# A change to a kernel

A Trainium2 kernel in Tile. Each change is traced through the code before it is run; then its result is given, and at the end why.

## The inputs

From the reference program:

~~~python
D_MODEL = 2048
BATCH = 1
SEQ = 256
DEPTH = 1
MEM_LEN = 256
MIX_W = D_MODEL
LRU_W = MIX_W // 4
LRU_BLOCKS = 4
LRU_CONV = 4
LRU_C = 8.0
ML_W = 3 * MIX_W // 8
ML_HEADS = 4
ML_DH = ML_W // ML_HEADS
ML_QKV_BLOCK = 4
ML_CONV = 4
ML_CHUNK = 128
MO_W = MIX_W - LRU_W - ML_W
MO_HEADS = 6
MO_DH = MO_W // MO_HEADS
MOBA_BLOCK = 256
MOBA_TOPK = 3
MOBA_Q_CHUNK = 16
XA_HEADS = 4
XA_DH = 128
XA_W = XA_HEADS * XA_DH
RMS_EPS = 1e-6
LN_EPS = 1e-5
NEG_INF = -1e30
SPLIT_SIZES = (LRU_W, LRU_W, ML_W, ML_W, ML_W, ML_HEADS, ML_HEADS, MO_W, MO_W, MO_W, MO_W)
IN_COLS = sum(SPLIT_SIZES)
SPLIT_POINTS = tuple(int(v) for v in np.cumsum(SPLIT_SIZES)[:-1])
kernel_name = "hybrid_lru_mlstm_moba_block"
~~~

The reference program's inputs, by name, type and shape:

~~~text
x: float32 [1, 256, 2048]
mem: float32 [1, 256, 2048]
mix_norm_g: float32 [1, 2048]
w_in: float32 [1, 2048, 6408]
lru_conv_w: float32 [1, 4, 512]
lru_conv_b: float32 [1, 512]
lru_wa: float32 [1, 4, 128, 128]
lru_ba: float32 [1, 512]
lru_wx: float32 [1, 4, 128, 128]
lru_bx: float32 [1, 512]
lru_lambda: float32 [1, 512]
ml_conv_w: float32 [1, 4, 768]
ml_conv_b: float32 [1, 768]
ml_wq: float32 [1, 192, 4, 4]
ml_wk: float32 [1, 192, 4, 4]
ml_wv: float32 [1, 192, 4, 4]
ml_bi: float32 [1, 4]
ml_bf: float32 [1, 4]
ml_norm_g: float32 [1, 768]
w_out: float32 [1, 2048, 2048]
xa_norm_g: float32 [1, 2048]
mem_norm_g: float32 [1, 2048]
xa_wq: float32 [1, 2048, 512]
xa_wkv: float32 [1, 2048, 1024]
xa_wo: float32 [1, 512, 2048]
final_norm_g: float32 [2048]
~~~

## The kernel

This version passes the check below.

~~~python
from collections import deque
from contextlib import ExitStack
import concourse.bass as bass
import concourse.tile as tile
from concourse import mybir
from concourse._compat import with_exitstack
from concourse.masks import make_identity
F32 = mybir.dt.float32
F32R = mybir.dt.float32r
AF = mybir.ActivationFunctionType
OP = mybir.AluOpType
AX = mybir.AxisListType
PSUM = bass.MemoryType.PSUM
T = 256
D = 2048
NK = D // 128
ML_DH = 192
RMS_EPS = 1e-6
LN_EPS = 1e-5
SLOPES = [0.25, 0.0625, 0.015625, 0.00390625, 0.5, 0.125]
DH_SCALE = 128 ** -0.5
ML_SCALE = ML_DH ** -0.5
O_LX, O_LZ, O_U, O_O, O_Z, O_IF, O_Q, O_K, O_V, O_MZ = (
    0, 512, 1024, 1792, 2560, 3328, 3336, 4104, 4872, 5640)
def _cols(*starts):
    return [(s, 128) for s in starts]
def _t(off, *tiles):
    return [off + 128 * i for i in tiles]
GROUPS = [
    ("lx", "w_in", "W", "x", _cols(*_t(O_LX, 0, 1, 2, 3))),
    ("u0", "w_in", "W", "x", _cols(*_t(O_U, 0, 1, 2, 3))),
    ("u1", "w_in", "W", "x", _cols(*_t(O_U, 4, 5), *_t(O_LZ, 0, 1))),
    ("o0", "w_in", "X", "x", [(O_O, 384), (O_IF, 8)]),
    ("o1", "w_in", "X", "x", [(O_O + 384, 384)]),
    ("q0", "w_in", "W", "x", _cols(*_t(O_LZ, 2, 3), *_t(O_Q, 0, 1))),
    ("q1", "w_in", "W", "x", _cols(*_t(O_Q, 2, 3, 4, 5))),
    ("k0", "w_in", "W", "x", _cols(*_t(O_K, 0, 1, 2, 3))),
    ("k1", "w_in", "W", "x", _cols(*_t(O_K, 4, 5), *_t(O_Z, 0, 1))),
    ("v0", "w_in", "X", "x", [(O_V, 384)]),
    ("v1", "w_in", "X", "x", [(O_V + 384, 384)]),
    ("z0", "w_in", "W", "x", _cols(*_t(O_Z, 2, 3, 4, 5))),
    ("z1", "w_in", "W", "x", _cols(*_t(O_MZ, 0, 1, 2, 3))),
    ("z2", "w_in", "W", "x", _cols(*_t(O_MZ, 4, 5))),
    ("out0", "w_out", "X", "y", [(0, 512)]),
    ("out1", "w_out", "X", "y", [(512, 512)]),
    ("out2", "w_out", "X", "y", [(1024, 512)]),
    ("out3", "w_out", "X", "y", [(1536, 512)]),
    ("ck", "xa_wkv", "W", "m", _cols(0, 128, 256, 384)),
    ("cq", "xa_wq", "X", "h", [(0, 512)]),
    ("cv", "xa_wkv", "X", "m", [(512, 512)]),
    ("wo0", "xa_wo", "X", "c", [(0, 512)]),
    ("wo1", "xa_wo", "X", "c", [(512, 512)]),
    ("wo2", "xa_wo", "X", "c", [(1024, 512)]),
    ("wo3", "xa_wo", "X", "c", [(1536, 512)]),
]
VEC = [("mix_g", 16), ("xa_g", 16), ("mem_g", 16), ("cw", 16), ("cb", 4), ("ba", 4), ("bx", 4),
       ("lam", 4), ("mcw", 24), ("mcb", 6), ("ng", 6), ("wq", 24), ("wk", 24), ("wv", 24), ("bif", 8)]
VO = {}
_n = 0
for _name, _w in VEC:
    VO[_name] = _n
    _n += _w
NV = _n
def _chunks():
    out, off = [], 0
    for g, (name, mat, kind, act, cols) in enumerate(GROUPS):
        n = sum(c for _, c in cols)
        nk = 4 if mat == "xa_wo" else NK
        for j in range(nk // 2):
            out.append((g, j, n, off))
            off += 2 * 128 * n
    return out, off
CHUNKS, WS_SIZE = _chunks()
@with_exitstack
def kernel_body(ctx: ExitStack, tc: tile.TileContext, xT, memT, x, mem, ws, vec_d, lw_d, fg_d, out):
    nc = tc.nc
    V, S, P, G = nc.vector, nc.scalar, nc.tensor, nc.gpsimd
    cst = ctx.enter_context(tc.tile_pool(name="cst", bufs=1))
    acts = ctx.enter_context(tc.tile_pool(name="acts", bufs=8))
    wraw = ctx.enter_context(tc.tile_pool(name="wraw", bufs=4))
    whl = ctx.enter_context(tc.tile_pool(name="whl", bufs=6))
    stage = ctx.enter_context(tc.tile_pool(name="stage", bufs=2))
    wk = ctx.enter_context(tc.tile_pool(name="wk", bufs=1))
    bdp = ctx.enter_context(tc.tile_pool(name="bdp", bufs=2))
    sm = ctx.enter_context(tc.tile_pool(name="sm", bufs=1))
    accp = ctx.enter_context(tc.tile_pool(name="accp", bufs=2, space=PSUM))
    psp = ctx.enter_context(tc.tile_pool(name="psp", bufs=4, space=PSUM))
    ctx.enter_context(tc.manual_schedule())
    RAW_BUFS, SPLIT_AHEAD = 4, 4
    nps = [0]
    def ps():
        nps[0] += 1
        return psp.tile([128, 512], F32, tag="ps", name=f"ps{nps[0]}")
    def big(tag, *shape):
        n = 1
        for s in shape:
            n *= s
        t = wk.tile([128, 1556], F32, tag=f"w{tag}", name=f"w{tag}")
        v = t[:, :n]
        if len(shape) == 2:
            v = v.rearrange("p (a b) -> p a b", a=shape[0])
        elif len(shape) == 3:
            v = v.rearrange("p (a b c) -> p a b c", a=shape[0], b=shape[1])
        return v
    def small(name, *shape):
        t = sm.tile([128, *shape], F32, name=name, tag=name)
        return t
    def tt(out, a, b, op):
        V.tensor_tensor(out, a, b, op)
    def stt(out, a, s, b, op0, op1):
        V.scalar_tensor_tensor(out, a, s, b, op0=op0, op1=op1)
    raw, hi_w, lo_w = {}, {}, {}
    vec = cst.tile([128, NV], F32, name="vec")
    def vc(name, i, n=1):
        return vec[:, VO[name] + i:VO[name] + i + n]
    def load(i):
        if i >= len(CHUNKS):
            return
        g, j, n, off = CHUNKS[i]
        r = wraw.tile([128, 1024], F32, tag="raw", name=f"raw{i}")
        raw[i] = r
        if i < 2:
            for kk in range(2):
                nc.sync.dma_start(r[:, kk * n:kk * n + n], bass.AP(tensor=ws.tensor, offset=ws.offset + off + kk * n,
                                                                  ap=[[2 * n, 128], [1, n]]))
            return
        nc.sync.dma_start(r[:, :2 * n], bass.AP(tensor=ws.tensor, offset=ws.offset + off,
                                                ap=[[2 * n, 128], [1, 2 * n]]))
    def split(i):
        if i >= len(CHUNKS):
            return
        g, j, n, off = CHUNKS[i]
        r = raw.pop(i)
        h = whl.tile([128, 1024], F32R, tag="wh", name=f"wh{i}")
        l = whl.tile([128, 1024], F32R, tag="wl", name=f"wl{i}")
        if i < 2:
            for kk in range(2):
                sl = slice(kk * n, (kk + 1) * n)
                S.activation(h[:, sl], r[:, sl], AF.Copy)
                tt(l[:, sl], r[:, sl], h[:, sl].bitcast(F32), OP.subtract)
        elif GROUPS[g][0] == "cq":
            for kk in range(2):
                sl = slice(kk * n, (kk + 1) * n)
                gk = vc("xa_g", 2 * j + kk)
                S.activation(h[:, sl], r[:, sl], AF.Copy, scale=gk)
                stt(l[:, sl], r[:, sl], gk, h[:, sl].bitcast(F32), OP.mult, OP.subtract)
        else:
            S.activation(h[:, :2 * n], r[:, :2 * n], AF.Copy)
            tt(l[:, :2 * n], r[:, :2 * n], h[:, :2 * n].bitcast(F32), OP.subtract)
        hi_w[i], lo_w[i] = h, l
    act_hi = {"x": [None] * 8, "y": [None] * 8, "m": [None] * 8, "h": [None] * 8, "c": [None] * 2}
    act_lo = {"x": [None] * 8, "y": [None] * 8, "m": [None] * 8, "h": [None] * 8, "c": [None] * 2}
    def act_pair(which, j):
        tag = "y" if which in "ym" else "x"
        h = acts.tile([128, 512], F32R, tag="h" + tag, name=f"ah_{which}{j}")
        l = acts.tile([128, 512], F32R, tag="l" + tag, name=f"al_{which}{j}")
        act_hi[which][j], act_lo[which][j] = h, l
        return h, l
    staged = {}
    def stage_load(which, src, j):
        if which == "x":
            if j % 3 == 0:
                staged["big"] = big(5 + j // 3, 3, 2, 256)
            t = staged["big"][:, j % 3]
        else:
            t = stage.tile([128, 2, 256], F32, tag="st", name=f"st_{which}{j}")
        staged[which, j] = t
        nc.sync.dma_start(t, src[:, 2 * j:2 * j + 2, :])
    def stage_split(which, gname, j):
        t = staged.pop((which, j))
        h, l = act_pair(which, j)
        for kk in range(2):
            sl = slice(kk * 256, kk * 256 + 256)
            gk = vc(gname, 2 * j + kk)
            S.activation(h[:, sl], t[:, kk, :], AF.Copy, scale=gk)
            stt(l[:, sl], t[:, kk, :], gk, h[:, sl].bitcast(F32), OP.mult, OP.subtract)
        return t
    def split_pair(which, j, src):
        h, l = act_pair(which, j)
        S.activation(h, src, AF.Copy)
        tt(l, src, h.bitcast(F32), OP.subtract)
    acc = {}
    def mm(i):
        g, j, n, off = CHUNKS[i]
        name, mat, kind, act, cols = GROUPS[g]
        h, l = hi_w.pop(i), lo_w.pop(i)
        if j == 0:
            acc[g] = accp.tile([128, 2, 512], F32, tag="acc", name=f"acc_{name}")
        a = acc[g]
        xh, xl = act_hi[act][j], act_lo[act][j]
        for kk in range(2):
            first = j == 0 and kk == 0
            last = j == 7 and kk == 1
            if kind == "W":
                mv_h, mv_l = xh[:, kk * 256:kk * 256 + 256], xl[:, kk * 256:kk * 256 + 256]
                for m in range(n // 128):
                    o = a[:, m // 2, (m % 2) * 256:(m % 2) * 256 + 256]
                    sl = slice(kk * n + m * 128, kk * n + m * 128 + 128)
                    P.matmul(o, h[:, sl], mv_h, start=first and m % 2 == 0, stop=False, skip_group_check=True)
                    P.matmul(o, h[:, sl], mv_l, start=False, stop=False, skip_group_check=True)
                    P.matmul(o, l[:, sl], mv_h, start=False, stop=last, skip_group_check=True)
            else:
                mh, ml = h[:, kk * n:kk * n + n], l[:, kk * n:kk * n + n]
                for t in range(2):
                    o = a[:, t, :n]
                    sl = slice(kk * 256 + t * 128, kk * 256 + t * 128 + 128)
                    P.matmul(o, xh[:, sl], mh, start=first, stop=False)
                    P.matmul(o, xh[:, sl], ml, start=False, stop=False)
                    P.matmul(o, xl[:, sl], mh, start=False, stop=last)
    nc.scalar.dma_start(vec, vec_d)
    for j in range(3):
        stage_load("x", xT, j)
        load(j)
    ident = cst.tile([128, 128], F32, name="ident")
    make_identity(nc, ident)
    ones = cst.tile([128, 256], F32, name="ones")
    V.memset(ones, 1.0)
    lw = big(9, 8, 128)
    def iota_dist(tile_ap, base):
        n = tile_ap.shape[-1]
        G.iota(tile_ap, pattern=[[-1, n]], base=base, channel_multiplier=1, allow_small_or_imprecise_dtypes=True)
        G.affine_select(tile_ap, tile_ap, pattern=[[-1, n]], compare_op=OP.is_ge, fill=1e32, base=base,
                        channel_multiplier=1)
    dmask = cst.tile([128, 32, 4], F32, name="dmask")
    bd = {}
    def expand(name):
        t = bdp.tile([128, 6, 128], F32, name=f"bd_{name}", tag="bd")
        bd[name] = t
        for c in range(6):
            G.tensor_tensor(t[:, c, :].rearrange("p (b o) -> p b o", o=4), dmask,
                            vc(name, 4 * c, 4)[:, None, :].to_broadcast([128, 32, 4]), OP.mult)
    def late_consts():
        G.memset(dmask, 1.0)
        G.affine_select(dmask, dmask, pattern=[[-4, 32], [0, 4]], compare_op=OP.is_ge, fill=0.0, base=0,
                        channel_multiplier=1)
        G.affine_select(dmask, dmask, pattern=[[4, 32], [0, 4]], compare_op=OP.is_ge, fill=0.0, base=3,
                        channel_multiplier=-1)
        expand("wq")
        expand("wk")
    half = small("half", 8)
    V.memset(half, -0.5)
    def rstd_of(out_t, ssq, n, eps):
        V.tensor_scalar(out_t, ssq, 1.0 / n, eps, op0=OP.mult, op1=OP.add)
        w = out_t.shape[-1]
        G.tensor_tensor(out_t, out_t, half[:, :w], OP.pow)
    def log1p(out_t, e, name):
        n = e.shape[-1]
        s, q, s2 = small(name + "_s", n), small(name + "_q", n), small(name + "_s2", n)
        V.tensor_scalar(q, e, 2.0, None, op0=OP.add)
        V.reciprocal(q, q)
        tt(s, e, q, OP.mult)
        tt(s2, s, s, OP.mult)
        V.tensor_scalar(q, s2, 1.0 / 15.0, None, op0=OP.mult)
        for c in (13, 11, 9, 7, 5, 3):
            stt(q, q, 1.0 / c, s2, OP.add, OP.mult)
        stt(q, q, 1.0, s, OP.add, OP.mult)
        V.tensor_scalar(out_t, q, 2.0, None, op0=OP.mult)
    sp8, nsp8 = small("sp8", 4), small("nsp8", 4)
    def softplus_lam():
        lam = vc("lam", 0, 4)
        e, m = small("sp_e", 4), small("sp_m", 4)
        stt(e, lam, -1.0, lam, OP.mult, OP.max)
        S.activation(e, e, AF.Exp, scale=-1.0)
        log1p(sp8, e, "sp")
        V.tensor_scalar(m, lam, -1.0, 0.0, op0=OP.mult, op1=OP.max)
        tt(sp8, sp8, m, OP.add)
        V.tensor_scalar(sp8, sp8, 8.0, None, op0=OP.mult)
        V.tensor_scalar(nsp8, sp8, -1.0, None, op0=OP.mult)
    rstd = {}
    rrow = {}
    sq = {}
    def square(which, t, j):
        if j == 0:
            sq[which] = small("mask", 512)
            S.activation(sq[which], t.rearrange("p a b -> p (a b)"), AF.Square)
        else:
            q = small("yt", 512)
            S.activation(q, t.rearrange("p a b -> p (a b)"), AF.Square)
            G.tensor_tensor(sq[which], sq[which], q, OP.add)
    def stats(which):
        p = ps()
        for t in range(2):
            for kk in range(2):
                P.matmul(p[:, t:t + 1], sq[which][:, kk * 256 + t * 128:kk * 256 + t * 128 + 128], ones[:, 0:1],
                         start=kk == 0, stop=kk == 1)
        r = small(f"rstd_{which}", 2)
        rstd[which] = r
        rstd_of(r, p[:, 0:2], D, RMS_EPS)
        d = small("yt", 512)[:, :256].rearrange("p (a b) -> p a b", a=2)
        for t in range(2):
            V.tensor_scalar(d[:, t, :], ident, r[:, t:t + 1], None, op0=OP.mult)
        yield
        p = ps()
        P.matmul(p[:, :256], ones[:, :128], d.rearrange("p a b -> p (a b)"), start=True, stop=True)
        rr = small("rrow", 256)
        rrow[which] = rr
        S.activation(rr, p[:, :256], AF.Copy)
    def rb(which):
        return rrow[which][:, None, :].to_broadcast([128, 2, 256])
    def bank(a, b):
        return a[:, b, :].rearrange("p (a b) -> p a b", a=2)
    L = {}
    def lru_evac(a):
        xp = big(1, 4, 259)
        L["xp"] = xp
        V.memset(xp[:, :, 0:3], 0.0)
        for b in range(2):
            tt(xp[:, 2 * b:2 * b + 2, 3:259], bank(a, b), rb("x"), OP.mult)
        yield
    def lru_core():
        xp = L["xp"]
        xc = big(2, 4, 256)
        for c in range(4):
            S.activation(xc[:, c, :], xp[:, c, 0:256], AF.Identity, scale=vc("cw", 4 * c), bias=vc("cb", c))
            for j in range(1, 4):
                stt(xc[:, c, :], xp[:, c, j:j + 256], vc("cw", 4 * c + j), xc[:, c, :], OP.mult, OP.add)
            yield
        r, ig = big(3, 4, 256), big(4, 4, 256)
        for c in range(4):
            p = ps()
            P.matmul(p[:, :256], lw[:, c, :], xc[:, c, :], start=True, stop=True)
            P.matmul(p[:, 256:], lw[:, 4 + c, :], xc[:, c, :], start=True, stop=True)
            S.activation(r[:, c, :], p[:, :256], AF.Sigmoid, bias=vc("ba", c))
            S.activation(ig[:, c, :], p[:, 256:], AF.Sigmoid, bias=vc("bx", c))
            yield
        aa, th = big(5, 4, 256), big(6, 4, 256)
        for c in range(4):
            S.activation(aa[:, c, :], r[:, c, :], AF.Exp, scale=nsp8[:, c:c + 1])
            S.activation(th[:, c, :], r[:, c, :], AF.Tanh, scale=sp8[:, c:c + 1])
            if c % 2:
                yield
        tt(r, aa, aa, OP.mult)
        yield
        stt(th, r, 1.0, th, OP.add, OP.mult)
        yield
        S.activation(th, th, AF.Sqrt)
        tt(ig, ig, xc, OP.mult)
        yield
        tt(ig, th, ig, OP.mult)
        yield
        for c in range(4):
            V.tensor_tensor_scan(r[:, c, :], aa[:, c, :], ig[:, c, :], 0.0, op0=OP.mult, op1=OP.add)
        L["h"] = r
        yield
    def silu_evac(dst, a, b):
        tt(dst, bank(a, b), rb("x"), OP.mult)
        S.activation(dst, dst, AF.Silu)
    def lru_z(a, b, c):
        if c == 0:
            L["sz"] = big(1, 4, 256)
        silu_evac(L["sz"][:, c:c + 2, :], a, b)
        yield
    def lru_y():
        for j in range(2):
            yt = small("yt", 512)
            tt(yt, L["h"][:, 2 * j:2 * j + 2, :].rearrange("p a b -> p (a b)"),
               L["sz"][:, 2 * j:2 * j + 2, :].rearrange("p a b -> p (a b)"), OP.mult)
            split_pair("y", j, yt)
            yield
    M = {}
    def u_evac(a, b, c):
        if c == 0:
            M["u"] = big(7, 6, 259)
            V.memset(M["u"][:, :, 0:3], 0.0)
        tt(M["u"][:, c:c + 2, 3:259], bank(a, b), rb("x"), OP.mult)
        yield
    def ml_conv():
        u, uc = M["u"], big(8, 6, 256)
        M["uc"] = uc
        for c in range(6):
            S.activation(uc[:, c, :], u[:, c, 0:256], AF.Identity, scale=vc("mcw", 4 * c), bias=vc("mcb", c))
            for j in range(1, 4):
                stt(uc[:, c, :], u[:, c, j:j + 256], vc("mcw", 4 * c + j), uc[:, c, :], OP.mult, OP.add)
            yield
        for c in range(0, 6, 2):
            S.activation(uc[:, c:c + 2, :], uc[:, c:c + 2, :], AF.Silu)
        yield
        yield
    def o_evac(a, part):
        if part == 0:
            M["o"] = big(9, 2, 768)
            M["if"] = small("if", 2, 8)
            for t in range(2):
                stt(M["if"][:, t, :], a[:, t, 384:392], rstd["x"][:, t:t + 1], vc("bif", 0, 8), OP.mult, OP.add)
        for t in range(2):
            S.activation(M["o"][:, t, part * 384:part * 384 + 384], a[:, t, :384], AF.Sigmoid,
                         scale=rstd["x"][:, t:t + 1])
        yield
    def ml_gates():
        iff = M["if"]
        lf, e = small("lf", 8), small("lf_e", 8)
        f = iff[:, :, 4:8]
        e3 = e.rearrange("p (a b) -> p a b", a=2)
        lf3 = lf.rearrange("p (a b) -> p a b", a=2)
        stt(e3, f, -1.0, f, OP.mult, OP.max)
        S.activation(e, e, AF.Exp, scale=-1.0)
        log1p(lf, e, "lf")
        stt(lf3, f, 0.0, lf3, OP.min, OP.subtract)
        cmask = small("mask", 512)[:, :384]
        M["mask"] = cmask
        G.memset(cmask, 0.0)
        for sl, n in ((slice(0, 256), 256), (slice(256, 384), 128)):
            G.affine_select(cmask[:, sl], cmask[:, sl], pattern=[[1, n]], compare_op=OP.is_ge, fill=-1e30, base=0,
                            channel_multiplier=-1)
        w = big(6, 6, 256)[:4]
        sel = w[:, 4:6, :].rearrange("p a (b c) -> p (a b) c", b=2)
        M["sel"] = sel
        G.memset(sel, 1.0)
        for h in range(4):
            G.affine_select(sel[:, h, :], sel[:, h, :], pattern=[[0, 128]], compare_op=OP.is_equal, fill=0.0,
                            base=-h, channel_multiplier=1)
        yield
        p = ps()
        for t in range(2):
            P.transpose(p[:4, t * 128:t * 128 + 128], lf3[:, t, :], ident)
            P.transpose(p[:4, 256 + t * 128:256 + t * 128 + 128], iff[:, t, 0:4], ident)
        cb, av, cm, ncm = (w[:, i, :] for i in range(4))
        V.tensor_tensor_scan(cb, ones[:4, :], p[:4, 0:256], 0.0, op0=OP.mult, op1=OP.add)
        tt(av, p[:4, 256:512], cb, OP.subtract)
        V.tensor_tensor_scan(cm, ones[:4, :], av, 0.0, op0=OP.mult, op1=OP.max)
        V.tensor_scalar(ncm, cm, -1.0, None, op0=OP.mult)
        tt(cb, ncm, cb, OP.subtract)
        M["ncm"] = ncm
        yield
        p = ps()
        for t in range(2):
            P.transpose(p[:, t * 8:t * 8 + 4], av[:, t * 128:t * 128 + 128], ident[:4, :4])
            P.transpose(p[:, t * 8 + 4:t * 8 + 8], cb[:, t * 128:t * 128 + 128], ident[:4, :4])
        p3 = p[:, :16].rearrange("p (a b) -> p a b", a=2)
        acol, enb = small("acol", 2, 4), small("enb", 2, 4)
        V.tensor_copy(acol, p3[:, :, 0:4])
        S.activation(enb, p3[:, :, 4:8], AF.Exp)
        M["acol"], M["enb"] = acol, enb
        yield
    def ml_qkv():
        u, uc = M["u"], M["uc"]
        qT, kT, v = big(2, 6, 256), big(5, 6, 256), big(4, 2, 4, 193)
        M["q"], M["k"], M["v"] = qT, kT, v
        V.memset(v[:, :, :, 192:193], 1.0)
        for dst, w, sc in ((qT, "wq", 1.0), (kT, "wk", ML_SCALE)):
            for c in range(0, 6, 2):
                p = ps()
                for cc in range(2):
                    P.matmul(p[:, cc * 256:cc * 256 + 256], bd[w][:, c + cc, :], uc[:, c + cc, :], start=True, stop=True)
                S.activation(dst[:, c:c + 2, :], p.rearrange("p (a b) -> p a b", a=2), AF.Copy, scale=sc)
                yield
            if w == "wq":
                expand("wv")
        for t in range(2):
            for hp in range(2):
                p = ps()
                for c in range(3):
                    P.matmul(p[:, c * 128:c * 128 + 128], u[:, 3 * hp + c, 3 + t * 128:3 + t * 128 + 128],
                             bd["wv"][:, 3 * hp + c, :], start=True, stop=True)
                S.activation(v[:, t, 2 * hp:2 * hp + 2, 0:192], p[:, :384].rearrange("p (a b) -> p a b", a=2), AF.Copy)
            yield
    FULL = [0, 2, 3, 5]
    HALF = [(1, 0), (1, 64), (4, 0), (4, 64)]
    def ml_heads():
        qT, kT, v = M["q"], M["k"], M["v"]
        acol, ncm, cmask = M["acol"], M["ncm"], M["mask"]
        hh = big(3, 2, 768)
        M["h"] = hh
        E, Sp, PT, ND = {}, {}, {}, {}
        def scores(h):
            pn = ps()
            P.matmul(pn[:, :256], M["sel"][:, h, :], ncm, start=True, stop=True)
            e = small(f"mo_l{h % 2}", 384)
            E[h] = e
            stt(e[:, :256], pn[:, :256], acol[:, 0, h:h + 1], cmask[:, :256], OP.add, OP.add)
            stt(e[:, 256:], pn[:, 128:256], acol[:, 1, h:h + 1], cmask[:, 256:], OP.add, OP.add)
            S.activation(e, e, AF.Exp)
            p = ps()
            f, (hf, b) = FULL[h], HALF[h]
            for sl, s0, j0 in ((slice(0, 256), 0, 0), (slice(256, 384), 128, 128)):
                P.matmul(p[:, sl], kT[:, f, s0:s0 + 128], qT[:, f, j0:256], start=True, stop=False)
                P.matmul(p[:, sl], kT[b:b + 64, hf, s0:s0 + 128], qT[b:b + 64, hf, j0:256], start=False, stop=True)
            tt(e, p[:, :384], e, OP.mult)
        def values(h):
            e = E[h]
            for t in range(2):
                if h % 2 == 0:
                    ND[t] = ps()
                o = ND[t][:, (h % 2) * 193:(h % 2) * 193 + 193]
                P.matmul(o, e[:, t * 128:t * 128 + 128], v[:, 0, h, :], start=True, stop=t == 0)
                if t:
                    P.matmul(o, e[:, 256:384], v[:, 1, h, :], start=False, stop=True)
        def outputs(hp):
            for t in range(2):
                nd = ND[t][:, :386].rearrange("p (a b) -> p a b", a=2)
                rd = small("ml_rd", 2)
                tt(rd, nd[:, :, 192], M["enb"][:, t, 2 * hp:2 * hp + 2], OP.max)
                stt(rd, nd[:, :, 192], -1.0, rd, OP.mult, OP.max)
                V.reciprocal(rd, rd)
                for hh_ in range(2):
                    h = 2 * hp + hh_
                    sl = slice(h * 192, h * 192 + 192)
                    stt(hh[:, t, sl], nd[:, hh_, 0:192], rd[:, hh_:hh_ + 1], M["o"][:, t, sl], OP.mult, OP.mult)
        for n in range(6):
            if n < 4:
                scores(n)
            yield
            if 1 <= n <= 4:
                values(n - 1)
            yield
            if n in (2, 4):
                outputs(n // 2 - 1)
            yield
    def ml_norm():
        hh = M["h"]
        mv, rs = small("ml_mv", 8, 2), small("ml_rs", 8)
        for t in range(2):
            for h in range(4):
                st = small("ml_st", 6)
                V.bn_stats(st, hh[:, t, h * 192:h * 192 + 192])
                V.bn_aggr(mv[:, 4 * t + h, :], st)
            yield
        V.tensor_scalar(rs, mv[:, :, 1], LN_EPS, None, op0=OP.add)
        G.tensor_tensor(rs, rs, half[:, :8], OP.pow)
        yield
        for t in range(2):
            for h in range(4):
                sl = slice(h * 192, h * 192 + 192)
                i = 4 * t + h
                V.tensor_scalar(hh[:, t, sl], hh[:, t, sl], mv[:, i, 0:1], rs[:, i:i + 1], op0=OP.subtract, op1=OP.mult)
            yield
        hT = big(5, 6, 256)
        M["hT"] = hT
        for c in range(0, 6, 2):
            p = ps()
            for cc in range(2):
                for t in range(2):
                    P.transpose(p[:, cc * 256 + t * 128:cc * 256 + t * 128 + 128],
                                hh[:, t, (c + cc) * 128:(c + cc) * 128 + 128], ident)
            for cc in range(2):
                S.activation(hT[:, c + cc, :], p[:, cc * 256:cc * 256 + 256], AF.Copy, scale=vc("ng", c + cc))
            yield
    def ml_z(a, b, c):
        if c == 0:
            M["sz"] = big(6, 6, 256)
        silu_evac(M["sz"][:, c:c + 2, :], a, b)
        yield
    def gated_y(src, sz, base):
        for j in range(3):
            yt = small("yt", 512)
            tt(yt, src[:, 2 * j:2 * j + 2, :].rearrange("p a b -> p (a b)"),
               sz[:, 2 * j:2 * j + 2, :].rearrange("p a b -> p (a b)"), OP.mult)
            split_pair("y", base + j, yt)
            yield
    B = {}
    def qk_evac(which, tag, a, b, c):
        if c == 0:
            B[which] = big(tag, 6, 256)
        tt(B[which][:, c:c + 2, :], bank(a, b), rb("x"), OP.mult)
        yield
    def v_evac(a, part):
        if part == 0:
            B["v"] = big(9, 2, 768)
        for t in range(2):
            S.activation(B["v"][:, t, part * 384:part * 384 + 384], a[:, t, :384], AF.Copy, scale=rstd["x"][:, t:t + 1])
        yield
    def mo_heads():
        q, k, v = B["q"], B["k"], B["v"]
        dist = small("mask", 512)[:, :384]
        iota_dist(dist[:, :128], 0)
        iota_dist(dist[:, 128:], 128)
        oT = big(1, 6, 256)
        B["o"] = oT
        Lg, PT = {}, {}
        def scores(h):
            p = ps()
            P.matmul(p[:, 0:128], q[:, h, 0:128], k[:, h, 0:128], start=True, stop=True)
            P.matmul(p[:, 128:384], q[:, h, 128:256], k[:, h, :], start=True, stop=True)
            l = small(f"mo_l{h % 2}", 384)
            Lg[h] = l
            stt(l, dist, -SLOPES[h] / DH_SCALE, p[:, :384], OP.mult, OP.add)
            mx, sm_ = small(f"mo_mx{h % 3}", 2), small(f"mo_sm{h % 3}", 2)
            V.reduce_max(mx[:, 0:1], l[:, 0:128], axis=AX.X)
            V.reduce_max(mx[:, 1:2], l[:, 128:384], axis=AX.X)
            V.tensor_scalar(mx, mx, -DH_SCALE, None, op0=OP.mult)
            for t, sl in ((0, slice(0, 128)), (1, slice(128, 384))):
                S.activation(l[:, sl], l[:, sl], AF.Exp, scale=DH_SCALE, bias=mx[:, t:t + 1], accum_out=sm_[:, t:t + 1])
            V.reciprocal(sm_, sm_)
            for t, sl in ((0, slice(0, 128)), (1, slice(128, 384))):
                V.tensor_scalar(l[:, sl], l[:, sl], sm_[:, t:t + 1], None, op0=OP.mult)
        def transposes(h):
            l = Lg[h]
            p = ps()
            for i in range(3):
                P.transpose(p[:, i * 128:i * 128 + 128], l[:, i * 128:i * 128 + 128], ident)
            pt = small(f"mo_p{h % 2}", 384)
            PT[h] = pt
            S.activation(pt, p[:, :384], AF.Copy)
        def values(h):
            pt = PT[h]
            p = ps()
            vs = slice(h * 128, h * 128 + 128)
            P.matmul(p[:, 0:256], v[:, 0, vs], pt[:, 0:256], start=True, stop=False, skip_group_check=True)
            P.matmul(p[:, 128:256], v[:, 1, vs], pt[:, 256:384], start=False, stop=True, skip_group_check=True)
            V.tensor_copy(oT[:, h, :], p[:, 0:256])
        for n in range(8):
            if n >= 2:
                values(n - 2)
            if 1 <= n <= 6:
                transposes(n - 1)
            if n < 6:
                scores(n)
            yield
    def mo_z(a, b, c):
        if c == 0:
            B["sz"] = big(2, 6, 256)
        silu_evac(B["sz"][:, c:c + 2, :], a, b)
        yield
    def mo_y(j0, j1):
        for j in range(j0, j1):
            yt = small("yt", 512)
            tt(yt, B["o"][:, 2 * j:2 * j + 2, :].rearrange("p a b -> p (a b)"),
               B["sz"][:, 2 * j:2 * j + 2, :].rearrange("p a b -> p (a b)"), OP.mult)
            split_pair("y", 5 + j, yt)
            yield
    X1 = {}
    XT_TAGS = (3, 4, 7, 8)
    ssq1 = small("ssq1", 2, 4)
    def x1_load(g):
        X1[g] = big(XT_TAGS[g], 2, 512)
        nc.sync.dma_start(X1[g], bass.AP(tensor=x.tensor, offset=x.offset + g * 512,
                                         ap=[[D, 128], [128 * D, 2], [1, 512]]))
        return
        yield
    def x1_evac(a, g):
        t1 = X1[g]
        for t in range(2):
            tt(t1[:, t, :], a[:, t, :], t1[:, t, :], OP.add)
            junk = small("yt", 512)
            S.activation(junk, t1[:, t, :], AF.Square, accum_out=ssq1[:, t, g:g + 1])
        yield
        for j in range(2):
            p = ps()
            for kk in range(2):
                for t in range(2):
                    P.transpose(p[:, kk * 256 + t * 128:kk * 256 + t * 128 + 128],
                                t1[:, t, (2 * j + kk) * 128:(2 * j + kk) * 128 + 128], ident)
            split_pair("h", 2 * g + j, p)
            yield
    def x1_rstd():
        r = small("rstd_1", 2)
        rstd["1"] = r
        V.reduce_sum(r, ssq1, axis=AX.X)
        rstd_of(r, r, D, RMS_EPS)
        yield
    C = {}
    def ck_evac(a):
        C["k"] = big(1, 4, 256)
        for b in range(2):
            tt(C["k"][:, 2 * b:2 * b + 2, :], bank(a, b), rb("m"), OP.mult)
        yield
    def cq_evac(a):
        q = big(2, 2, 512)
        for t in range(2):
            S.activation(q[:, t, :], a[:, t, :], AF.Copy, scale=rstd["1"][:, t:t + 1])
        yield
        qT = big(5, 2, 512)
        for t in range(2):
            p = ps()
            for h in range(4):
                P.transpose(p[:, h * 128:h * 128 + 128], q[:, t, h * 128:h * 128 + 128], ident)
            S.activation(qT[:, t, :], p, AF.Copy)
        yield
        pr = [big(6, 4, 256), big(9, 4, 256)]
        for t in range(2):
            mx, sm_ = small(f"ca_mx{t}", 4), small(f"ca_sm{t}", 4)
            for hp in range(2):
                p = ps()
                for hh_ in range(2):
                    h = 2 * hp + hh_
                    P.matmul(p[:, hh_ * 256:hh_ * 256 + 256], qT[:, t, h * 128:h * 128 + 128], C["k"][:, h, :],
                             start=True, stop=True)
                V.reduce_max(mx[:, 2 * hp:2 * hp + 2], p.rearrange("p (a b) -> p a b", a=2), axis=AX.X)
                V.tensor_scalar(mx[:, 2 * hp:2 * hp + 2], mx[:, 2 * hp:2 * hp + 2], -DH_SCALE, None, op0=OP.mult)
                for hh_ in range(2):
                    h = 2 * hp + hh_
                    S.activation(pr[t][:, h, :], p[:, hh_ * 256:hh_ * 256 + 256], AF.Exp, scale=DH_SCALE,
                                 bias=mx[:, h:h + 1], accum_out=sm_[:, h:h + 1])
            V.reciprocal(sm_, sm_)
            for h in range(4):
                V.tensor_scalar(pr[t][:, h, :], pr[t][:, h, :], sm_[:, h:h + 1], None, op0=OP.mult)
            yield
        C["pT"] = [big(2, 4, 2, 128), big(5, 4, 2, 128)]
        for t in range(2):
            for hp in range(2):
                p = ps()
                for i in range(4):
                    h, m = 2 * hp + i // 2, i % 2
                    P.transpose(p[:, i * 128:i * 128 + 128], pr[t][:, h, m * 128:m * 128 + 128], ident)
                S.activation(C["pT"][t][:, 2 * hp:2 * hp + 2, :, :].rearrange("p a b c -> p (a b c)"), p, AF.Copy)
            yield
    def cv_out(a):
        v = big(6, 2, 512)
        for t in range(2):
            S.activation(v[:, t, :], a[:, t, :], AF.Copy, scale=rstd["m"][:, t:t + 1])
        C["oh"], C["ol"] = [], []
        for t in range(2):
            p = ps()
            for h in range(4):
                for m in range(2):
                    P.matmul(p[:, h * 128:h * 128 + 128], v[:, m, h * 128:h * 128 + 128], C["pT"][t][:, h, m, :],
                             start=m == 0, stop=m == 1)
            oh, ol = act_pair("c", t)
            S.activation(oh, p, AF.Copy)
            tt(ol, p, oh.bitcast(F32), OP.subtract)
            C["oh"].append(oh)
            C["ol"].append(ol)
    ssq2 = small("ssq2", 2, 4)
    fgt = []
    def fg_load(tags):
        for i, tag in enumerate(tags):
            t = big(tag, 1024)
            fgt.append(t)
            nc.sync.dma_start(t, bass.AP(tensor=fg_d.tensor, offset=fg_d.offset + i * 1024, ap=[[0, 128], [1, 1024]]))
    def wo_unit(first, g, t):
        p = ps()
        for h in range(4):
            i = first + 2 * g + h // 2
            hw, lw_ = hi_w[i], lo_w[i]
            sl, n = slice(h * 128, h * 128 + 128), (h % 2) * 512
            P.matmul(p, C["oh"][t][:, sl], hw[:, n:n + 512], start=h == 0, stop=False)
            P.matmul(p, C["oh"][t][:, sl], lw_[:, n:n + 512], start=False, stop=False)
            P.matmul(p, C["ol"][t][:, sl], hw[:, n:n + 512], start=False, stop=h == 3)
        x1 = X1[g][:, t, :]
        tt(x1, p, x1, OP.add)
        S.activation(p, x1, AF.Square, accum_out=ssq2[:, t, g:g + 1])
        tt(x1, x1, fgt[g // 2][:, (g % 2) * 512:(g % 2) * 512 + 512], OP.mult)
    def final(t):
        r = small(f"rstd_2{t}", 1)
        V.reduce_sum(r, ssq2[:, t, :], axis=AX.X)
        rstd_of(r, r, D, RMS_EPS)
        for g in range(4):
            x1 = X1[g][:, t, :]
            if g % 2:
                S.activation(x1, x1, AF.Copy, scale=r)
                nc.scalar.dma_start(out[t * 128:t * 128 + 128, g * 512:g * 512 + 512], x1)
            else:
                V.tensor_scalar(x1, x1, r, None, op0=OP.mult)
                nc.sync.dma_start(out[t * 128:t * 128 + 128, g * 512:g * 512 + 512], x1)
    queue = deque()
    def bg(*gens):
        queue.extend(gens)
    def urgent(*gens):
        for g in reversed(gens):
            queue.appendleft(g)
    def step():
        while queue:
            try:
                next(queue[0])
                return
            except StopIteration:
                queue.popleft()
    def drain():
        while queue:
            step()
    def call(f, *args):
        f(*args)
        yield
    def done(name, a):
        if name == "lx":
            urgent(lru_evac(a))
            bg(call(softplus_lam), lru_core())
        elif name == "u0":
            urgent(u_evac(a, 0, 0), u_evac(a, 1, 2))
        elif name == "u1":
            urgent(u_evac(a, 0, 4), lru_z(a, 1, 0))
            bg(ml_conv(), ml_qkv())
        elif name == "o0":
            urgent(o_evac(a, 0))
            bg(ml_gates())
        elif name == "o1":
            urgent(o_evac(a, 1))
        elif name == "q0":
            urgent(lru_z(a, 0, 2), qk_evac("q", 7, a, 1, 0))
            bg(lru_y(), ml_heads())
        elif name == "q1":
            urgent(qk_evac("q", 7, a, 0, 2), qk_evac("q", 7, a, 1, 4))
        elif name == "k0":
            urgent(qk_evac("k", 8, a, 0, 0), qk_evac("k", 8, a, 1, 2))
            bg(ml_norm())
        elif name == "k1":
            urgent(qk_evac("k", 8, a, 0, 4), ml_z(a, 1, 0))
        elif name == "v0":
            urgent(v_evac(a, 0))
        elif name == "v1":
            urgent(v_evac(a, 1))
            bg(mo_heads())
        elif name == "z0":
            urgent(ml_z(a, 0, 2), ml_z(a, 1, 4))
            bg(gated_y(M["hT"], M["sz"], 2))
        elif name == "z1":
            urgent(mo_z(a, 0, 0), mo_z(a, 1, 2))
            bg(mo_y(0, 2))
        elif name == "z2":
            urgent(mo_z(a, 0, 4))
            bg(mo_y(2, 3), x1_load(0), x1_load(1), x1_load(2), x1_load(3))
        elif name.startswith("out"):
            g = int(name[3])
            urgent(x1_evac(a, g))
            if g == 3:
                bg(x1_rstd(), stats("m"))
        elif name == "ck":
            urgent(ck_evac(a))
        elif name == "cq":
            urgent(cq_evac(a))
        elif name == "cv":
            C["acc"] = a
    first_wo = next(i for i, c in enumerate(CHUNKS) if GROUPS[c[0]][0] == "wo0")
    NS = first_wo
    xt = {}
    for j in range(2):
        xt[j] = stage_split("x", "mix_g", j)
        split(j)
    for j in range(3, 8):
        stage_load("x", xT, j)
        if j < 6:
            load(j)
    nl, nsx, nsp, nsq = 6, 2, 2, 0
    for i in range(NS):
        while nsx < 8 and nsx <= i + 2:
            xt[nsx] = stage_split("x", "mix_g", nsx)
            nsx += 1
        while nsp <= min(i + SPLIT_AHEAD, max(i + 2, 2 * i - 2)):
            split(nsp)
            nsp += 1
            while nl < nsp + RAW_BUFS:
                load(nl)
                nl += 1
        mm(i)
        if i == 0:
            late_consts()
        if i == 3:
            nc.sync.dma_start(lw, lw_d)
        while nsq < nsx and nsq < 2 * i - 2:
            square("x", xt[nsq], nsq)
            nsq += 1
            if nsq == 8:
                bg(stats("x"))
        g, j = CHUNKS[i][:2]
        if GROUPS[g][0] == "out3":
            if j == 0:
                stage_load("m", memT, 0)
                stage_load("m", memT, 1)
            square("m", stage_split("m", "mem_g", j), j)
            if j < 6:
                stage_load("m", memT, j + 2)
        if j == 7:
            done(GROUPS[g][0], acc.pop(g))
        step()
    drain()
    cv_out(C["acc"])
    fg_load((1, 9))
    while nsp < first_wo + 6:
        split(nsp)
        nsp += 1
        load(nl)
        nl += 1
    wo_unit(first_wo, 0, 0)
    wo_unit(first_wo, 0, 1)
    while nsp < len(CHUNKS):
        split(nsp)
        nsp += 1
    for g in range(1, 4):
        wo_unit(first_wo, g, 0)
    final(0)
    for g in range(1, 4):
        wo_unit(first_wo, g, 1)
    final(1)
def kernel(**inputs):
    import numpy as np
    import concourse.bacc as bacc
    from concourse.bass_utils import run_bass_kernel_spmd
    a = {k: np.asarray(v) for k, v in inputs.items()}
    x, mem = a["x"][0], a["mem"][0]
    def tok_t(m):
        return np.ascontiguousarray(m.T.reshape(NK, 128, T).transpose(1, 0, 2))
    mats = {k: a[k][0] for k in ("w_in", "w_out", "xa_wq", "xa_wkv", "xa_wo")}
    parts = []
    for name, mat, kind, act, cols in GROUPS:
        w = np.concatenate([mats[mat][:, s:s + c] for s, c in cols], axis=1)
        n = w.shape[1]
        w = w.reshape(-1, 2, 128, n).transpose(0, 2, 1, 3)
        parts.append(w.reshape(-1))
    ws = np.concatenate(parts)
    def col(v):
        return v.reshape(-1, 128).T
    def taps(w):
        return w.T.reshape(-1, 128, 4).transpose(1, 0, 2).reshape(128, -1)
    def blocks(w):
        return w.reshape(6, 128, 4).transpose(1, 0, 2).reshape(128, 24)
    vec = np.concatenate([
        col(a["mix_norm_g"][0]), col(a["xa_norm_g"][0]), col(a["mem_norm_g"][0]),
        taps(a["lru_conv_w"][0]), col(a["lru_conv_b"][0]), col(a["lru_ba"][0]), col(a["lru_bx"][0]),
        col(a["lru_lambda"][0]), taps(a["ml_conv_w"][0]), col(a["ml_conv_b"][0]), col(a["ml_norm_g"][0]),
        blocks(a["ml_wq"][0]), blocks(a["ml_wk"][0]), blocks(a["ml_wv"][0]),
        np.tile(np.concatenate([a["ml_bi"][0], a["ml_bf"][0]])[None, :], (128, 1))], axis=1)
    lw = np.concatenate([a["lru_wa"][0], a["lru_wx"][0]], axis=0).transpose(1, 0, 2)
    arrays = {"xT": tok_t(x), "memT": tok_t(mem), "x": x, "mem": mem, "ws": ws, "vec": vec, "lw": lw,
              "fg": a["final_norm_g"]}
    arrays = {k: np.ascontiguousarray(v) for k, v in arrays.items()}
    nc = bacc.Bacc("TRN2", target_bir_lowering=False, num_devices=1)
    aps = [nc.dram_tensor(k, v.shape, F32, kind="ExternalInput").ap() for k, v in arrays.items()]
    out = nc.dram_tensor("out", (T, D), F32, kind="ExternalOutput").ap()
    with tile.TileContext(nc) as tc:
        kernel_body(tc, *aps, out)
    r = run_bass_kernel_spmd(nc, [arrays], core_ids=[0])
    return r.results[0]["out"].reshape(1, T, D)
~~~

## The check

Each version is built for the chip and then run in the instruction-level simulator with its race detector on. The run must end, and the outputs must be finite and agree with the reference within bounds. A version can fail by a data race, a semaphore race, a deadlock, NaN or inf, wrong values, a read of memory that it has not written, or a refusal by the build. The simulator fills memory that was never written with NaN and refuses most reads of bytes that still belong to an earlier tile. Tile gives a tile its slot at its first write; tiles of one tag take their slots in the order in which the code first writes them, while other ready work may be reordered; a deadlock over slots is found when the kernel is built.

## Change 1, to the kernel above

~~~diff
--- before.py
+++ after.py
@@ -79,7 +79,6 @@
     acts = ctx.enter_context(tc.tile_pool(name="acts", bufs=8))
     wraw = ctx.enter_context(tc.tile_pool(name="wraw", bufs=4))
     whl = ctx.enter_context(tc.tile_pool(name="whl", bufs=6))
-    stage = ctx.enter_context(tc.tile_pool(name="stage", bufs=2))
     wk = ctx.enter_context(tc.tile_pool(name="wk", bufs=1))
     bdp = ctx.enter_context(tc.tile_pool(name="bdp", bufs=2))
     sm = ctx.enter_context(tc.tile_pool(name="sm", bufs=1))
@@ -158,23 +157,19 @@
         return h, l
     staged = {}
     def stage_load(which, src, j):
-        if which == "x":
-            if j % 3 == 0:
-                staged["big"] = big(5 + j // 3, 3, 2, 256)
-            t = staged["big"][:, j % 3]
-        else:
-            t = stage.tile([128, 2, 256], F32, tag="st", name=f"st_{which}{j}")
+        if j % 3 == 0:
+            staged["big"] = big({"x": (5, 6, 7), "m": (5, 6, 9)}[which][j // 3], 3, 2, 256)
+        t = staged["big"][:, j % 3]
         staged[which, j] = t
         nc.sync.dma_start(t, src[:, 2 * j:2 * j + 2, :])
     def stage_split(which, gname, j):
-        t = staged.pop((which, j))
+        t = staged[which, j]
         h, l = act_pair(which, j)
         for kk in range(2):
             sl = slice(kk * 256, kk * 256 + 256)
             gk = vc(gname, 2 * j + kk)
             S.activation(h[:, sl], t[:, kk, :], AF.Copy, scale=gk)
             stt(l[:, sl], t[:, kk, :], gk, h[:, sl].bitcast(F32), OP.mult, OP.subtract)
-        return t
     def split_pair(which, j, src):
         h, l = act_pair(which, j)
         S.activation(h, src, AF.Copy)
@@ -269,7 +264,8 @@
     rstd = {}
     rrow = {}
     sq = {}
-    def square(which, t, j):
+    def square(which, j):
+        t = staged[which, j]
         if j == 0:
             sq[which] = small("mask", 512)
             S.activation(sq[which], t.rearrange("p a b -> p (a b)"), AF.Square)
@@ -465,7 +461,7 @@
         def scores(h):
             pn = ps()
             P.matmul(pn[:, :256], M["sel"][:, h, :], ncm, start=True, stop=True)
-            e = small(f"mo_l{h % 2}", 384)
+            e = small(f"mo_l{h % 3}", 384)
             E[h] = e
             stt(e[:, :256], pn[:, :256], acol[:, 0, h:h + 1], cmask[:, :256], OP.add, OP.add)
             stt(e[:, 256:], pn[:, 128:256], acol[:, 1, h:h + 1], cmask[:, 256:], OP.add, OP.add)
@@ -571,7 +567,7 @@
             p = ps()
             P.matmul(p[:, 0:128], q[:, h, 0:128], k[:, h, 0:128], start=True, stop=True)
             P.matmul(p[:, 128:384], q[:, h, 128:256], k[:, h, :], start=True, stop=True)
-            l = small(f"mo_l{h % 2}", 384)
+            l = small(f"mo_l{h % 3}", 384)
             Lg[h] = l
             stt(l, dist, -SLOPES[h] / DH_SCALE, p[:, :384], OP.mult, OP.add)
             mx, sm_ = small(f"mo_mx{h % 3}", 2), small(f"mo_sm{h % 3}", 2)
@@ -598,11 +594,11 @@
             P.matmul(p[:, 0:256], v[:, 0, vs], pt[:, 0:256], start=True, stop=False, skip_group_check=True)
             P.matmul(p[:, 128:256], v[:, 1, vs], pt[:, 256:384], start=False, stop=True, skip_group_check=True)
             V.tensor_copy(oT[:, h, :], p[:, 0:256])
-        for n in range(8):
-            if n >= 2:
-                values(n - 2)
-            if 1 <= n <= 6:
-                transposes(n - 1)
+        for n in range(9):
+            if n >= 3:
+                values(n - 3)
+            if 2 <= n <= 7:
+                transposes(n - 2)
             if n < 6:
                 scores(n)
             yield
@@ -712,6 +708,7 @@
             C["ol"].append(ol)
     ssq2 = small("ssq2", 2, 4)
     fgt = []
+    XG = {}
     def fg_load(tags):
         for i, tag in enumerate(tags):
             t = big(tag, 1024)
@@ -729,13 +726,15 @@
         x1 = X1[g][:, t, :]
         tt(x1, p, x1, OP.add)
         S.activation(p, x1, AF.Square, accum_out=ssq2[:, t, g:g + 1])
-        tt(x1, x1, fgt[g // 2][:, (g % 2) * 512:(g % 2) * 512 + 512], OP.mult)
+        xg = acts.tile([128, 512], F32, tag="hy", name=f"xg{g}{t}")
+        XG[g, t] = xg
+        tt(xg, x1, fgt[g // 2][:, (g % 2) * 512:(g % 2) * 512 + 512], OP.mult)
     def final(t):
         r = small(f"rstd_2{t}", 1)
         V.reduce_sum(r, ssq2[:, t, :], axis=AX.X)
         rstd_of(r, r, D, RMS_EPS)
         for g in range(4):
-            x1 = X1[g][:, t, :]
+            x1 = XG[g, t]
             if g % 2:
                 S.activation(x1, x1, AF.Copy, scale=r)
                 nc.scalar.dma_start(out[t * 128:t * 128 + 128, g * 512:g * 512 + 512], x1)
@@ -758,13 +757,24 @@
     def drain():
         while queue:
             step()
+    def idle(n):
+        for _ in range(n):
+            yield
+    def mem_stats():
+        for j in range(8):
+            stage_load("m", memT, j)
+        yield
+        for j in range(8):
+            square("m", j)
+            yield
+        yield from idle(2)
+        yield from stats("m")
     def call(f, *args):
         f(*args)
         yield
     def done(name, a):
         if name == "lx":
-            urgent(lru_evac(a))
-            bg(call(softplus_lam), lru_core())
+            bg(idle(5), stats("x"), idle(1), lru_evac(a), call(softplus_lam), lru_core())
         elif name == "u0":
             urgent(u_evac(a, 0, 0), u_evac(a, 1, 2))
         elif name == "u1":
@@ -798,12 +808,12 @@
             bg(mo_y(0, 2))
         elif name == "z2":
             urgent(mo_z(a, 0, 4))
-            bg(mo_y(2, 3), x1_load(0), x1_load(1), x1_load(2), x1_load(3))
+            bg(mo_y(2, 3), x1_load(0), x1_load(1), x1_load(2), x1_load(3), mem_stats())
         elif name.startswith("out"):
             g = int(name[3])
             urgent(x1_evac(a, g))
             if g == 3:
-                bg(x1_rstd(), stats("m"))
+                bg(x1_rstd())
         elif name == "ck":
             urgent(ck_evac(a))
         elif name == "cq":
@@ -812,9 +822,8 @@
             C["acc"] = a
     first_wo = next(i for i, c in enumerate(CHUNKS) if GROUPS[c[0]][0] == "wo0")
     NS = first_wo
-    xt = {}
     for j in range(2):
-        xt[j] = stage_split("x", "mix_g", j)
+        stage_split("x", "mix_g", j)
         split(j)
     for j in range(3, 8):
         stage_load("x", xT, j)
@@ -823,7 +832,7 @@
     nl, nsx, nsp, nsq = 6, 2, 2, 0
     for i in range(NS):
         while nsx < 8 and nsx <= i + 2:
-            xt[nsx] = stage_split("x", "mix_g", nsx)
+            stage_split("x", "mix_g", nsx)
             nsx += 1
         while nsp <= min(i + SPLIT_AHEAD, max(i + 2, 2 * i - 2)):
             split(nsp)
@@ -836,19 +845,12 @@
             late_consts()
         if i == 3:
             nc.sync.dma_start(lw, lw_d)
-        while nsq < nsx and nsq < 2 * i - 2:
-            square("x", xt[nsq], nsq)
+        while nsq < 8 and nsq < i - 1:
+            square("x", nsq)
             nsq += 1
-            if nsq == 8:
-                bg(stats("x"))
         g, j = CHUNKS[i][:2]
         if GROUPS[g][0] == "out3":
-            if j == 0:
-                stage_load("m", memT, 0)
-                stage_load("m", memT, 1)
-            square("m", stage_split("m", "mem_g", j), j)
-            if j < 6:
-                stage_load("m", memT, j + 2)
+            stage_split("m", "mem_g", j)
         if j == 7:
             done(GROUPS[g][0], acc.pop(g))
         step()
~~~

### Trace

1. The diff, hunk by hunk.
   - Pool `stage` (tag `st`, 2 bufs of 2048 bytes) goes.
   - `stage_load` puts memT into `big` tags 5, 6, 9. `stage_split` no longer pops or returns its tile.
   - `square` fetches `staged[which, j]`.
   - `mo_l{h % 2}` becomes `% 3` in both head routines, adding tag `mo_l2`.
   - `mo_heads` gets 9 trips, with transposes and values one trip later.
   - `wo_unit` writes new `xg` tiles in `acts` tag `hy`, and `final` reads them.
   - `idle` and `mem_stats` are new. `lx` now queues `idle(5), stats("x"), idle(1), lru_evac(a), ...` at the back.
   - `z2` queues `mem_stats()`, and `out3` keeps only `stage_split`.
   - The x squares run at `nsq < i - 1`.

2. Space. The removed `st` slots free 4096 bytes per partition. `mo_l2` adds 384 × 4 = 1536 bytes. `xg` is 512 fp32, the size of the `hy` tiles. The total shrinks.

3. `xg` in tag `hy`. Is an older tile still needed there? The 8 y tiles end with `out3`, and the 8 m tiles end with `ck` and `cv`, whose matmuls precede any `wo_unit`. Eight `xg` tiles follow for 8 slots. Each is written by `tt(xg, x1, ...)` before `final` reads it. This closes.

4. x staging and squares. `square` j is issued at i = j + 2, so j = 7 lands at i = 9. The x data sits in tags 5, 6, 7, and the earliest reuse is `u_evac` on tag 7 at i = 15. Every x square precedes that.

5. When does the lx accumulator leave PSUM? `step()` consumes one yield per trip. `done("lx")` happens at i = 7, before that trip's step.
   - `idle(5)` takes i = 7 to 11.
   - `stats` yields at 12. Its second half runs at 13, where `idle(1)` yields.
   - `lru_evac` runs at 14.
   
   `accp` has 2 slots, and the third group (`u1`) starts at i = 16, so the evacuation is written in time. `rstd` and `rrow` exist for it.

6. The delay also pushes everything behind it in the one queue, and `big` has `bufs=1` per tag. Do later urgent writers still come after the last readers? Yields per generator:
   - `lru_core`: 4 + 4 + 2 + 5 = 15.
   - `ml_conv`: 6 + 2 = 8.
   - `ml_qkv`: 3 + 3 + 2 = 8, with `u` read in yields 7 and 8.
   - `ml_gates`: 3. `lru_y`: 2. `ml_heads`: 18.

7. The old timeline, for comparison. `lru_evac` ran at 7, softplus at 8, and `lru_core` at 9–14, 17–22 and 25–27. `ml_conv` took 28–30 and 32–36. `ml_qkv` took 37, 38 and 40–45. `q0` then put `lru_z` at 47 and `qk_evac("q", 7, ...)` at 48, after the last read of `u` at 45.

8. The new timeline.
   - 15, 16: the two `u_evac`. 17: softplus. 18–22: `lru_core` 1–5.
   - 23, 24: `u1` urgent work. Here `lru_z` retakes tag 1 after the `xp` reads of 18–21, so that reuse closes.
   - 25–30: `lru_core` 6–11. 31: `o_evac` retakes tag 9 after the `lw` reads, which end at 27. This closes too.
   - 32–35: `lru_core` 12–15. 36–38: `ml_conv` 1–3. 39: `o_evac` part 1. 40–44: `ml_conv` 4–8.
   - 45, 46: `ml_qkv` 1–2. 47: `lru_z`. 48: `qk_evac("q", 7, ...)`.
   - 49–54: `ml_qkv` 3–8.

9. The collision on tag 7. `B[which] = big(tag, 6, 256)` is first written at i = 48 by `tt(B[which][:, c:c + 2, :], ...)` on VectorE. The sole `w7` slot still holds `M["u"]`. The matmuls `P.matmul(..., u[:, 3 * hp + c, ...], bd["wv"]...)` come at 53 and 54. A slot is released only after all accessors of its tile, so the vector write waits for TensorE matmuls written five trips later.

10. Can those matmuls be reached while VectorE waits? Splits run up to `i + SPLIT_AHEAD`. At i = 48, before the step, chunks through 52 are split. `split(53)` comes at i = 49, and its `tt(l..., OP.subtract)` is behind the blocked write in VectorE's written order. `mm(53)` needs `lo_w[53]` and precedes the step of trip 53 on TensorE. The cycle is: q write → release of `u` → matmul at 53 → `mm(53)` → `split(53)` → q write. The Trainium skill states that VectorE is strict FIFO and that matmuls start and complete in program order, so no vector instruction or matmul overtakes in hardware.

11. Could the builder break the cycle by moving other vector work ahead of the q write? The `u` reads do not depend on q, so free reordering could. The kernel enters `tc.manual_schedule()`, which points to the written order being kept. Its body is not printed, so some doubt remains.

12. Is this the only displaced reuse? Continuing: 55, 56 `q1`; 57–59 `ml_gates`; 60, 61 `lru_y`; 62 `ml_heads` 1; 63, 64 `k0`, whose tag 8 is free since 54; 65–70 `ml_heads` 2–7.
    - At 71, 72 `k1` runs, and `ml_z` takes `big(6, 6, 256)` at 72. `scores(3)` is `ml_heads` yield 10, at 75, and still reads `M["sel"]` and `ncm` in tag 6.
    - At 79 `v_evac` takes tag 9 while `outputs(1)`, yield 15 at 81, still reads `M["o"]`.
    
    Two more reuses are therefore inverted.

13. Remaining places.
    - `ml_norm` sets `M["hT"]` at 91, before `z0` reads it at 95.
    - The memT loads run at 114, after `gated_y` (107–109) and `mo_heads`, so tags 5, 6, 9 are free. The squares of `mem_stats` need them first, and `out3` from 136.
    - In `mo_heads`, `scores(h + 3)` reuses a `mo_l` tag one trip after `transposes(h)`. That order holds.

14. Weighing. The staging, `xg` and three-way `mo_l` changes close. The eight-trip delay of the queue makes the tag 7 write precede the last reads of `u`, and two more tags follow the same way. The first to be met is tag 7 at i = 48, as a slot wait that closes on itself. The forecast is a deadlock found at the build, unless the scheduler is free to hoist the later splits.

Verdict before the run: it deadlocks (chance of passing: 14 in 100).

### Result

The version deadlocked.

~~~text
DeadlockException: Deadlock detected!
Tile w7_1683 (needed by I-1684, InstTensorTensor from kernel.py::108) is waiting for a slot of tag 'w7' (without tag= or offset=, a tile's tag is its name) of pool 'wk' (bufs=1); all of that tag's slots are held by w7_740.
Tile raw57_1689 (needed by I-1690, InstDMACopy from kernel.py::126) is waiting for a slot of tag 'raw' of pool 'wraw' (bufs=4); all of that tag's slots are held by raw53_1552, raw54_1590, raw55_1624, raw56_1656.
If the tiles on a line above must be live at the same time, raise bufs= for their tag or give some of them another tag.
  line 911, in kernel: with tile.TileContext(nc) as tc:
~~~

## Trying a fix

Steps 9 and 10 found this: w7_1683, needed by I-1684 from line 108, is the q tile waiting for w7_740, `M["u"]`; the raw57_1689 line follows from it. The repair is to repay the queue's delay; one extra step in seven early trips also cures step 12's tags.

~~~diff
--- before.py
+++ after.py
@@ -855,4 +855,6 @@
             done(GROUPS[g][0], acc.pop(g))
         step()
+        if 16 < i < 24:
+            step()
     drain()
     cv_out(C["acc"])
~~~

Trips 17 to 23 repay seven steps, so `lru_core` ends at 27 and `ml_qkv` at 45, before q takes tag 7 at 48. `scores(3)` runs at 66 before tag 6 turns over at 72, and `outputs(1)` at 73 before tag 9 at 79. No memory is added. The early `lru_z` at 23 follows all `xp` reads. The memory loads at 113 and their late statistics remain the main risk, since the deadlock hid them. Chance of passing: 86 in 100.

The patched version passed the check.

The run confirms that the seven added steps cure the fault; the patched version was not run on a chip. The idle steps, late statistics and other hunks stay. Given up is the spreading of work: seven trips write two steps each. Trip 24 still writes `lru_core` 12, where the first kernel writes `lru_z`; from trip 25 the queue is level with the first kernel's, until `mo_heads` takes its added trip. The window is fixed to these trip numbers. Step 12's tags were recounted as cured, and no hunk was tested alone.

## Why change 1 failed

The rule that decides the case: a slot frees only after all accessors of its tile, and the engines' written order lets no later work past the block. The failing run shows the slot wait; the cycle through the engines is read from the code. In the first kernel the last read of `u`, at trip 45, was written before the q write at 48, so the wait pointed only backwards.

On a chip. The build stops while the instructions are being ordered, so no program exists and nothing reaches a chip.

The trace in hindsight. The forecast was right. Steps 8 to 10 decided it.

One count is false. Step 12 says "tag 8 is free since 54": `uc` is last read by the k matmuls at 52; only `u` lasts to 54. Step 14's "eight-trip delay" holds for the start of `ml_qkv`, which moves from 37 to 45; the last `u` read moves nine trips, from 45 to 54.

Step 11 rested on the unprinted body of `manual_schedule()`. The result settles that the builder did not hoist the later splits out of the cycle.

Step 12's two further inversions stood in the failing code, but the build stopped before it reached them. In the patched version, recounted, `scores(3)` falls at 66 before `ml_z` at 72, and `outputs(1)` at 73 before `v_evac` at 79, so neither remains.

To carry over. When a change delays work in a shared one-step-per-trip queue, recount the trip of each tile's last read against the urgent write that takes the same single-buffer tag. Then check whether work that those last reads wait for stands behind the blocked write on its engine.
